# A change to a kernel

A Trainium2 kernel in raw Bass. Each change is traced through the code before it is run; then its result is given, and at the end why.

## The inputs

From the reference program:

~~~python
D_MODEL = 1024
BATCH = 1
SEQ = 256
DEPTH = 2
N_MIXERS = 2
N_HEADS = 8
HEAD_DIM = D_MODEL // N_HEADS
DIFF_HALF = HEAD_DIM // 2
MOBA_BLOCK = 256
MOBA_TOPK = 3
Q_BLOCK = 128
D_FF = -(-8 * D_MODEL // (3 * 256)) * 256
N_BUCKETS = 32
MAX_EXACT = N_BUCKETS // 2
MAX_DISTANCE = 2048
N_MOBA_LAYERS = (DEPTH + 1) // 2
N_DIFF_LAYERS = DEPTH // 2
RMS_EPS = 1e-6
NEG_INF = -1e30
DEPTH_2 = 1
N_MIXERS_2 = 3
CONF_CONV_WIDTH = 31
POOL_WINDOWS = (2, 4, 8, 16)
POOL_GROUPS = len(POOL_WINDOWS)
POOL_GROUP_DIM = D_MODEL // POOL_GROUPS
SHORT_CONV_WIDTH = 3
FFN_CONV_WIDTH = 3
D_FF_2 = 2816
LN_EPS = 1e-5
N_A = (DEPTH_2 + N_MIXERS_2 - 1) // N_MIXERS_2
N_B = (DEPTH_2 + N_MIXERS_2 - 2) // N_MIXERS_2
N_C = (DEPTH_2 + N_MIXERS_2 - 3) // N_MIXERS_2
_drawn_inputs = setup_inputs
def setup_inputs(seed=0):
    out = dict(first_inputs(seed))
    for name, value in second_inputs(seed + 1).items():
        if name != "x":
            out[name + "_2"] = value
    return out
def setup_inputs(seed=0):
    import zlib
    import numpy as np
    out = dict(_drawn_inputs(seed))
    spreads = {}
    factors = {'mod_b_2': 2.814,
     'norm_pre_mix_2': 5.671,
     'norm_post_mix_2': 6.04,
     'norm_pre_ffn_2': 4.676,
     'norm_post_ffn_2': 6.213,
     'a_pw1_b_2': 8.0,
     'a_dw_b_2': 7.641,
     'a_ln_g_2': 5.156,
     'a_ln_b_2': 8.0,
     'a_pw2_b_2': 8.0,
     'f_dw_b_2': 8.0}
    for name, (base, spread) in spreads.items():
        noise = np.random.default_rng([zlib.crc32(name.encode()), seed]).standard_normal(out[name].shape)
        drawn = base * np.exp(spread * noise) if base else spread * noise
        out[name] = __import__('jax').numpy.asarray(drawn.astype(out[name].dtype))
    for name, factor in factors.items():
        out[name] = (out[name] * factor).astype(out[name].dtype)
    return out
~~~

## The kernel

This version passes the check below. Parts that the changes do not touch are left out, as marked.

~~~python
from contextlib import ExitStack
import concourse.bass as bass
from concourse import mybir
F32 = mybir.dt.float32
F32R = mybir.dt.float32r
ALU = mybir.AluOpType
ACT = mybir.ActivationFunctionType
AX = mybir.AxisListType
P = 128
S = 256
D = 1024
H = 8
KT = D // P
TT = S // P
FT = 22
# ... lines 16 to 18 left out
EPS, LN_EPS = 1e-6, 1e-5
# ... lines 20 to 25 left out
LAST = 5
# ... lines 27 to 31 left out
USE = {0: (0, 0, 0, 0), 1: (4, 4, 4, 4), 2: (15, 15, 15, 4), 3: (19, 19, 19, 8),
# ... lines 33 to 37 left out
NI_A, NI_F, NI_C = H // 2, FT // 2, KT // 2
def build(nc, x, c, rel_bias, ada_w, ada_b, norm_g, moba_w_qkv, moba_w_o, diff_w_qkv, diff_w_o,
# ... lines 40 to 43 left out
    with ExitStack() as ctx:
        def sb(name, shape, dt=F32):
            return ctx.enter_context(nc.sbuf_tensor(name, shape, dt))
        def sem(name):
            return ctx.enter_context(nc.semaphore(name))
# ... lines 49 to 54 left out
        xt_eps = sb("xt", [P, TT, D + 1])
        xs_pad = sb("xs", [P, TT, D + 1])
# ... lines 57 to 73 left out
        Y = ctx.enter_context(nc.psum_tensor("Y", [P, 4, 512], F32))
        work = ctx.enter_context(nc.psum_tensor("work", [P, 4, 512], F32))
# ... lines 76 to 79 left out
        vv = mix[:, 512:1024].rearrange("p (t n) -> p t n", t=TT)
# ... lines 81 to 104 left out
        par_bank = [Y[:, 3, 0:PAR_ROWS[0]]]
        for bank, g0, g1 in ((1, 1, 4), (2, 4, 6)):
            for g in range(g0, g1):
                at = sum(PAR_ROWS[g0:g])
                par_bank.append(Y[:, bank, at:at + PAR_ROWS[g]])
        def x_parts(s, k0, k1):
            if s == 0 and k0 == 4:
                return Y[:, 2, :].rearrange("p (k n) -> p k n", k=2)
            banks, at = ((work, 0), (Y, 0), (Y, 2), (work, 2))[k0 // 2]
# ... lines 114 to 119 left out
        mod_bank = {s: Y[:, 3, :] if s == 0 else work[:, 3, :] for s in range(6)}
        ssx, rsx = small[:, 0:2], small[:, 4:6]
        msy, rsy = small[:, 8:10], small[:, 10:12]
        ssy = sb("ssy", [P, 2 * TT])
# ... lines 124 to 135 left out
        used = [sem(f"unit_multiplied{u}") for u in range(8)]
# ... lines 137 to 149 left out
        ssy_done, msy_done, rsy_done = sem("ssy_done"), sem("msy_done"), sem("rsy_done")
        xs_ready = sem("xs_ready")
        hT, h32v, h32a, hhi, hlo = sem("hT"), sem("h32v"), sem("h32a"), sem("h_hi_done"), sem("h_lo_done")
        x_ready, y_done, y_tmp = sem("x_ready"), sem("y_done"), sem("y_tmp")
# ... lines 154 to 179 left out
        def sweep(eng, peel, n, s, body):
# ... lines 181 to 186 left out
            elif end > peel:
# ... lines 188 to 201 left out
        def _(sp):
# ... lines 203 to 213 left out
            def unit(s, p, i, j):
# ... lines 215 to 217 left out
                elif s == 4:
# ... lines 219 to 221 left out
                load(2 * p + j, i + USE[s][p], src)
# ... lines 223 to 229 left out
            def first_block(b):
                for q in range(KT):
                    if b and q == 0:
                        sp.wait_ge(first_mm, 1)
                    elif b:
# ... lines 235 to 248 left out
            for s in range(LAST + 1):
                more = s < LAST
                if s in (0, 2):
                    def attention_loads(i, j):
                        if isinstance(i, int) and i == NI_A:
                            if more:
                                units(s + 1, (0, 1), 0, j)
                            unit(s, 3, i - 1, j)
                            if more:
# ... lines 258 to 266 left out
                    for i in range(1, NI_A):
                        attention_loads(i, 0)
                        attention_loads(i, 1)
                    attention_loads(NI_A, 0)
                    attention_loads(NI_A, 1)
                elif s == 4:
# ... lines 273 to 275 left out
                    if more:
                        units(5, (0, 1), 0, 0)
                        units(5, (0, 1), 0, 1)
                    pw2_pair(2, 2, USE[4][2] + 1)
                    pw2_pair(3, 3, USE[4][3] + 1)
                    if more:
                        units(5, (2,), 0, 0)
                        units(5, (2,), 0, 1)
                else:
                    def ffn_loads(i, j, odd=None):
# ... lines 286 to 288 left out
                        elif isinstance(i, int) and i <= 2:
# ... lines 290 to 298 left out
                        if not (isinstance(i, int) and i == NI_F):
                            units(s, (0, 1), i, j)
                        elif more:
# ... lines 302 to 305 left out
                    with sp.Fori(5, NI_F - 1, 2) as i:
# ... lines 307 to 309 left out
                    ffn_loads(NI_F, 0)
                    ffn_loads(NI_F, 1)
                    if more:
# ... lines 313 to 315 left out
                        else:
                            pw2_pair(0, 2, USE[4][2])
                            pw2_pair(1, 3, USE[4][3])
                        for q in range(4, KT):
                            ada_rows(s // 2 + 1, 2 * (NBLK - 2), q)
            for t in range(TT):
                sp.wait_ge(x_ready, 2 * LAST + t + 1)
                sp.dma_start(out[0, t * P:(t + 1) * P, :], xt[:, t, :]).then_inc(stored, 16)
            sp.wait_ge(stored, 16 * TT)
        @block.gpsimd
        def _(pool):
# ... lines 327 to 342 left out
            def rstd_y(s, t):
                c = slice(t, t + 1)
                pool.wait_ge(msy_done, 2 * s + t + 1)
                pool.tensor_tensor(rsy[:, c], msy[:, c], mhalf, ALU.pow).then_inc(rsy_done, 1)
            def channel_taps(T, j):
# ... lines 348 to 352 left out
                pool.tensor_scalar(taps[:, j, 0:CONV].rearrange("p (c t) -> p c t", t=1),
                                   adw[:, :, T:T + 1], 1.0, None, ALU.mult).then_inc(taps_ready, 1)
                pool.tensor_scalar(taps[:, j, CONV:CONV + 3].rearrange("p (c t) -> p c t", t=1),
                                   bias[:, :, T:T + 1], 1.0, None, ALU.mult).then_inc(taps_ready, 1)
                pool.tensor_scalar(taps[:, j, 36:36 + 2 * NP].rearrange("p (t w c) -> p t w c", t=1, w=2),
                                   tap_parts[:, T:T + 1, :, :], 1.0, None, ALU.mult).then_inc(taps_ready, 1)
# ... lines 359 to 364 left out
            pool.memset(eps2, 2 * EPS).then_inc(consts, 1)
            pool.memset(xt_eps[:, :, D:D + 1], (D * EPS) ** 0.5).then_inc(consts, 1)
            acc_init(2, 0, 2 * D, 6 * D)
            pool.wait_ge(consts, 5)
            for s in range(LAST + 1):
                for t in range(TT):
# ... lines 371 to 377 left out
                elif s in (1, 3):
# ... lines 379 to 391 left out
                if s == 2:
                    def head_rstd(i):
                        for at in range(2 * TT):
                            t = at % TT
                            pool.wait_ge(oss, i * 4 + at + 1)
                            pool.tensor_tensor(mso[:, t:t + 1], sso[:, t:t + 1], eps2, ALU.add).then_inc(oms, 1)
# ... lines 398 to 400 left out
                    with pool.Fori(0, NI_A) as i:
# ... lines 402 to 407 left out
                if s == 4:
# ... lines 409 to 411 left out
                    pool.tensor_tensor(ln_rs, ln_ms, mhalf.broadcast_to([P, TT]), ALU.pow).then_inc(lrs_done, 1)
                for t in range(TT):
                    rstd_y(s, t)
        @block.tensor
        def _(pe):
            def col_product(dst, u, n, early=None, before=None):
                pe.wait_ge(lo[u], n + 1)
                for k in range(KT):
                    if early is not None and (k % 2 == 0 or k == 1):
                        pe.wait_ge(hlo, h_parts_before(early) + (1, 2, 3, 0, 4, 0, 5)[k])
                    ws = slice(k * P, (k + 1) * P)
# ... lines 423 to 427 left out
                mm.then_inc(used[u], 1)
            def row_tile(a_h, a_l, u, n, t, first=False, end=False):
                pe.wait_ge(lo[u], n + 1)
                ts = slice(t * P, (t + 1) * P)
                parts = ((a_h, whi), (a_h, wlo), (a_l, whi))
                if end:
                    for f in range(2):
                        for m, (a, w) in enumerate(parts):
                            mm = pe.matmul(Y[:, 2 * t + f, :], a[:, ts], w[:, u, f * 512:(f + 1) * 512],
                                           start=False, stop=(m == 2))
                        mm.then_inc(*((used[u], 1) if t and f else (y_done, 1)))
                else:
                    for m, (a, w) in enumerate(parts):
                        for f in range(2):
                            mm = pe.matmul(Y[:, 2 * t + f, :], a[:, ts], w[:, u, f * 512:(f + 1) * 512],
                                           start=(first and m == 0), stop=False)
                    if t == TT - 1:
                        mm.then_inc(used[u], 1)
            def row_quarter(a_h, a_l, u, n, q, first=False):
                t, f = q // 2, q % 2
                pe.wait_ge(lo[u], n + 1)
                for m, (a, w) in enumerate(((a_h, whi), (a_h, wlo), (a_l, whi))):
                    mm = pe.matmul(Y[:, q, :], a[:, t * P:(t + 1) * P], w[:, u, f * 512:(f + 1) * 512],
# ... lines 451 to 481 left out
            def pre_norm(s):
# ... lines 483 to 485 left out
                for t in range(TT):
                    pe.wait_ge(xs_ready, 2 * s + t + 1)
                    for k in range(KT):
# ... lines 489 to 491 left out
                        if t == TT - 1:
# ... lines 493 to 499 left out
            def first_sums(b):
                for n in range(KT):
                    if n == 0 and b:
                        pe.wait_ge(first_half, 1)
                    elif n == 0 or (b and n == KT // 2):
# ... lines 505 to 520 left out
            pe.matmul(Y[0:H, 0, 0:REL], relt[:], onehot, start=True, stop=True).then_inc(rel_mm, 1)
# ... lines 522 to 530 left out
            def attention(s):
                hb, rb, nb, nb3 = HEADS[s], ROWS[s], USE[s][0], USE[s][3]
                def head_out_T(T, n):
                    pe.wait_ge(osn, (T - hb) * 2 + 2)
                    pe.wait_ge(v_ev, n)
                    for t in range(TT):
                        mm = pe.transpose(work[:, 1, S + t * P:S + (t + 1) * P], osc[:, t * P:(t + 1) * P], ident[:])
                    mm.then_inc(oT_mm, 1)
                def probs_T(T, more=True):
                    pe.wait_ge(p_done, T * 2 + 2)
                    pe.wait_ge(q_ev, (T + 2 if more else T + 1))
# ... lines 542 to 544 left out
                def head_values(i, j):
# ... lines 546 to 549 left out
                    v0, v1 = (vv[:, t, j * P:(j + 1) * P] for t in range(TT))
# ... lines 551 to 559 left out
                def scores(T):
# ... lines 561 to 565 left out
                    else:
                        need(pe, sb_done, (T - hb) * 2 + HEADS[2])
                        for g in range(2):
                            half = slice(g * 64, (g + 1) * 64)
# ... lines 570 to 574 left out
                def values(T, n):
# ... lines 576 to 580 left out
                    for t in range(TT):
                        ts = slice(t * P, (t + 1) * P)
                        for k in range(KT):
                            ws = slice(k * P, (k + 1) * P)
# ... lines 585 to 587 left out
                    mm.then_inc(used[5], 1)
# ... lines 589 to 598 left out
                def step(i, j):
# ... lines 600 to 602 left out
                    col_product(work[:, 0, 0:S], j, i + nb, s if n == 0 else None, used[4] if j else None)
# ... lines 604 to 621 left out
                for i in range(NI_A):
# ... lines 623 to 625 left out
                if s == 0:
                    probs_T(T - 1, more=False)
                    pe.wait_ge(sb_done, H)
                    pe.wait_ge(v_ev, NI_A)
                    mod_gate_a(0)
                    head_values(NI_A - 1, 1)
                    w_o(NI_A - 1, 0)
                else:
                    w_o(NI_A - 2, 1)
                    head_out_T(T - 2, T // 2)
                    probs_T(T - 1, more=False)
# ... lines 637 to 639 left out
                    head_values(NI_A - 1, 1)
                    w_o(NI_A - 1, 0)
                    head_out_T(T - 1, T // 2)
                    mod_gate_half(2 * D, GATE_BANK[2], 1).then_inc(mod_ga, 1)
                w_o(NI_A - 1, 1, end=True)
                pe.wait_ge(pT_ev, T)
                mod_next(s // 2)
            def gated(s):
                rb, fb, nb, nb2 = ROWS[s], STEPS[s], USE[s][0], USE[s][2]
# ... lines 649 to 651 left out
                def last_down(j, t):
                    pe.wait_ge(alo, rb + FT - 1 + j)
                    row_tile(a_hi[:, j, :], a_lo[:, j, :], 4 + j, NI_F - 1 + nb2, t, end=bool(j))
# ... lines 655 to 672 left out
                with pe.Fori(1, NI_F - 1) as i:
# ... lines 674 to 677 left out
                products(NI_F - 1, 0)
                down(NI_F - 2, 1)
                products(NI_F - 1, 1)
# ... lines 681 to 688 left out
            def conformer():
                nb, fb = USE[4][0], STEPS[4]
                def conv(i, j, half_way=None):
# ... lines 692 to 694 left out
                    for m in range(NP):
                        pe.wait_ge(diag_done, T * NP + (m + 1))
                        for n, (w, u) in enumerate(((0, u_hi), (0, u_lo), (1, u_hi))):
                            mm = pe.matmul(Y[:, j, 0:S], diag[w][:, m, :], u[:, j, m:m + S],
# ... lines 699 to 702 left out
                def mean_sum(t, first=False, end=False):
                    pe.wait_ge(conv_done, t + 1)
                    mm = pe.matmul(Y[:, 2, 0:S], ones[:], convT[:, bass.ds(t, 1), :].rearrange("p a n -> p (a n)"),
# ... lines 706 to 708 left out
                def step(i, j):
# ... lines 710 to 719 left out
                    elif not start:
# ... lines 721 to 723 left out
                def both(i, more):
# ... lines 725 to 730 left out
                def b2_bank(bank):
                    f = bank % 2
                    pe.matmul(Y[:, bank, :], ones[0:1, :], b2row[:, f * 512:(f + 1) * 512],
# ... lines 734 to 740 left out
                def square_sums(r, ks):
                    for t in range(TT):
# ... lines 743 to 755 left out
                for t in range(TT):
# ... lines 757 to 761 left out
                for ks, tiles in (((0,), (0, 1)), ((1,), (0, 1)), ((2,), (0, 1)), ((3,), (0, 1)),
                                  ((4, 5, 6, 7), (0,)), ((4, 5, 6, 7), (1,))):
                    for t in tiles:
                        for k in ks:
                            r, j = k // 2, k % 2
                            pe.wait_ge(p_lo, k + 1 if r == 0 else r + 2)
                            row_tile(h_hi[:, k, :], h_lo[:, k, :], 4 + 2 * (r % 2) + j,
                                     USE[4][2 + r % 2] + r // 2, t, end=(k == KT - 1))
                mod_next(2)
            for s in range(LAST + 1):
# ... lines 772 to 778 left out
                elif s == 4:
# ... lines 780 to 783 left out
        def _(act):
            def prep(u, n):
                act.wait_ge(ld[u], n * 16 + 16)
                need(act, used[u], n)
                act.activation(whi[:, u, :], raw[:, u, :], ACT.Copy).then_inc(hi[u], 1)
            def pre_stats(s):
                if s == 0:
                    act.wait_ge(consts, 5)
                for t in range(TT):
# ... lines 793 to 804 left out
            for t in range(TT):
# ... lines 806 to 826 left out
            for t in range(TT):
# ... lines 828 to 830 left out
            for bank, g0, g1 in ((1, 1, 4), (2, 4, 6)):
                n = sum(PAR_ROWS[g0:g1])
                act.wait_ge(par_T, g1)
                act.activation(cols[:, at:at + n], Y[:, bank, 0:n], ACT.Copy).then_inc(cols_ready, 1)
# ... lines 835 to 865 left out
            def post_norm(s, u, n):
                for t in range(TT):
                    for f in range(2):
                        b = 2 * t + f
                        if b < 3:
                            act.wait_ge(y_done, 3 * s + b + 1)
                        else:
                            act.wait_ge(used[u], n + 1)
                        act.activation(xs[:, t, f * 512:(f + 1) * 512], Y[:, b, :], ACT.Square, scale=D ** -0.5,
                                       accum_out=ssy[:, b:b + 1]).then_inc(ssy_done, 1)
            def attention(s):
                hb, rb, nb, nb3 = HEADS[s], ROWS[s], USE[s][0], USE[s][3]
# ... lines 878 to 882 left out
                def out_hi(i, j):
# ... lines 884 to 889 left out
                    need(act, used[6 + j], i + nb3)
                    act.activation(a_hi[:, j, :], src, ACT.Copy, scale=by).then_inc(ahi, 1)
                def squares(T):
                    act.wait_ge(ocp, T - hb + 1)
                    for t in range(TT):
# ... lines 895 to 897 left out
                def step(i, j):
# ... lines 899 to 901 left out
                    act.wait_ge(used[j], i + (nb + 1))
                    need(act, s_mm, T)
                    act.activation(qk[:, 0:S], work[:, 0, 0:S], ACT.Copy).then_inc(q_ev, 1)
                    act.wait_ge(used[2 + j], i + (nb + 1))
# ... lines 906 to 914 left out
                    elif not last:
# ... lines 916 to 929 left out
                    elif n:
                        prep(7 - j, (n - 1) // 2 + nb3)
                    if j == 0:
                        act.wait_ge(used[5], i + (nb + 1))
# ... lines 934 to 943 left out
                for i in range(NI_A):
# ... lines 945 to 947 left out
                if s == 2:
                    out_hi(NI_A - 1, 0)
                probs_T(T - 1)
                if s == 2:
                    prep(7, NI_A - 1 + nb3)
                    squares(T - 1)
                out_hi(NI_A - 1, 1)
            def gated(s):
                rb, fb, nb, nb2 = ROWS[s], STEPS[s], USE[s][0], USE[s][2]
                gate = gate_of[s]
                def step(i, j, more):
# ... lines 959 to 962 left out
                    act.wait_ge(used[j], i + (nb + 1))
                    if not start:
                        act.wait_ge(act_done, F - 1)
                    if s == 5:
# ... lines 967 to 969 left out
                        if more:
# ... lines 971 to 973 left out
                    else:
                        act.activation(gate[:, j, :], work[:, 2 * j, 0:S], ACT.Silu).then_inc(gate_done, 1)
                        if more:
                            prep(j, i + (nb + 1))
                    last = isinstance(i, int) and i == NI_F - 1 and j == 1
                    if more and not last:
                        prep(2 + j, i + (nb + 1))
                    act.wait_ge(act_done, F + 1)
                    need(act, used[4 + j], i + nb2)
                    act.activation(a_hi[:, j, :], act32[:, j, :], ACT.Copy).then_inc(ahi, 1)
                    if more and last:
                        prep(2 + j, i + (nb + 1))
                def both(i, more):
                    step(i, 0, more)
                    step(i, 1, more)
                sweep(act, 1, NI_F, s, both)
            def conformer():
                nb, fb = USE[4][0], STEPS[4]
                gate = gate_of[4]
                for j in range(2):
                    act.wait_ge(used[6 + j], USE[4][3])
                def step(i, j, more):
# ... lines 996 to 1007 left out
                    if more:
# ... lines 1009 to 1012 left out
                    act.wait_ge(used[2 + j], i + (nb + 1))
# ... lines 1014 to 1017 left out
                    if more:
# ... lines 1019 to 1025 left out
                def both(i, more):
                    step(i, 0, more)
                    step(i, 1, more)
# ... lines 1029 to 1034 left out
                for j in range(2):
                    prep(6 + j, USE[4][3])
# ... lines 1037 to 1041 left out
                for n, ks in enumerate(((0,), (1,), (2, 3), (4, 5), (6, 7))):
# ... lines 1043 to 1048 left out
                    hs = slice(ks[0], ks[-1] + 1)
                    act.activation(h_hi[:, hs, :], convT[:, hs, :], ACT.Copy).then_inc(p_hi, 1)
                for p in (2, 3):
                    for j in range(2):
                        prep(2 * p + j, USE[4][p] + 1)
            for s in range(LAST + 1):
# ... lines 1055 to 1058 left out
                if s in (1, 3):
                    prep(1, USE[s][0])
                    prep(3, USE[s][1])
                    prep(5, USE[s][2])
                else:
                    for j in range(2):
                        prep(4 + j, USE[s][2])
# ... lines 1066 to 1069 left out
                if s in (0, 2):
                    attention(s)
                    post_norm(s, 7, USE[s][3] + NI_A - 1)
                elif s == 4:
                    conformer()
                    post_norm(s, 7, USE[4][3] + 1)
                else:
                    gated(s)
                    post_norm(s, 5, USE[s][2] + NI_F - 1)
        @block.vector
        def _(dve):
            def prep(u, n):
                dve.wait_ge(hi[u], n + 1)
                dve.tensor_tensor(wlo[:, u, :], raw[:, u, :], whi[:, u, :].bitcast(F32),
                                  ALU.subtract).then_inc(lo[u], 1)
            def gemv_step(layer, b2, q):
# ... lines 1086 to 1090 left out
                dve.scalar_tensor_tensor(at, ada_raw[:, q % 4, :], csil[:, ccol:ccol + 1], at,
                                         ALU.mult, ALU.add).then_inc(gemv, 1)
            def first_step(b, q):
                dve.wait_ge(first_ld(q), 16 * (b + 1))
                at, w, by = acc[:, b * D:(b + 1) * D], first_raw(q), csil[:, q:q + 1]
                if q == 1:
                    dve.tensor_scalar(at, w, by, None, ALU.mult).then_inc(gemv, 2)
                    return
                dve.wait_ge(gemv, b * 8 + q)
                if b and q == KT - 1:
                    for lo_c, hi_c, done in ((0, HALF, first_half), (HALF, D, gemv)):
                        dve.scalar_tensor_tensor(at[:, lo_c:hi_c], w[:, lo_c:hi_c], by, at[:, lo_c:hi_c], ALU.mult,
                                                 ALU.add).then_inc(done, 1)
                else:
                    dve.scalar_tensor_tensor(at, w, by, at, ALU.mult, ALU.add).then_inc(gemv, 1)
            def gemv_start(n):
                dve.wait_ge(acc_bias[n - 1], 16)
            def columns(s):
                dve.wait_ge(mod_cols, s + 1)
                dve.wait_ge(cols_ready, 2)
                dve.scalar_tensor_tensor(colA[:], mod_bank[s][:, KT:2 * KT], 1.0,
                                         cols[:, NORM + KT * s:NORM + KT * (s + 1)], ALU.add, ALU.mult)
                dve.tensor_copy(colB[:], mod_bank[s][:, 0:KT]).then_inc(mod_cols_used, 1)
            def pre_norm(s):
                if s:
                    for t in range(TT):
                        dve.wait_ge(rsx_done, 2 * s + t + 1)
                        dve.tensor_scalar(xs[:, t, :], xt[:, t, :], rsx[:, t:t + 1], None,
                                          ALU.mult).then_inc(xs_ready, 1)
                        if t == 0:
                            columns(s)
                else:
                    columns(s)
                dve.wait_ge(mod_cols_used, s + 1)
                def scaled(k):
                    dve.wait_ge(hT, KT * s + k + 1)
                    bank = x_bank(s, k)
                    dve.tensor_scalar(bank, bank, colA[:, k:k + 1], colB[:, k:k + 1], ALU.mult,
                                      ALU.add).then_inc(h32v, 1)
                def low(k0, k1, n):
                    dve.wait_ge(hhi, h_parts_before(s) + n)
                    dve.tensor_tensor(h_lo[:, k0:k1, :], x_parts(s, k0, k1), h_hi[:, k0:k1, :].bitcast(F32),
                                      ALU.subtract).then_inc(hlo, 1)
                scaled(0)
                scaled(1)
                low(0, 1, 1)
                scaled(3)
                low(1, 2, 2)
                scaled(4)
                low(2, 4, 3)
                scaled(7)
                low(4, 6, 4)
                low(6, 8, 5)
            dve.wait_ge(csil_ready, 1)
            for b in range(FIRST):
                for q in range(1, KT):
                    first_step(b, q)
                if b == 0:
                    dve.wait_ge(rel_mm, 1)
                    dve.tensor_tensor(relrow, Y[0:H, 0, 0:REL], relrow, ALU.add).then_inc(rel_row, 1)
            prep(0, 0)
            def gate_a(s):
                dve.wait_ge(mod_ga, s // 2 + 1)
                dve.wait_ge(gain_loaded, 32 * (s // 2 + 1))
                b = GATE_BANK[s]
                dve.tensor_tensor(Ga[:], work[:, b:b + 2, :].rearrange("p a b -> p (a b)"), Ga[:],
                                  ALU.mult).then_inc(mod_ga_used, 1)
            def gate_f(s):
                dve.wait_ge(mod_gf, s // 2 + 1)
# ... lines 1160 to 1183 stand in the diff
                    R = i * 2 + (rb + j)
                    dve.wait_ge(ahi, R + 1)
                    high = a_hi[:, j, :].bitcast(F32)
                    if s == 0:
                        dve.tensor_tensor(a_lo[:, j, :], work[:, 3, 0:S], high, ALU.subtract).then_inc(alo, 1)
                    else:
                        dve.scalar_tensor_tensor(a_lo[:, j, :], work[:, 1, S:2 * S], subg, high, ALU.mult,
                                                 ALU.subtract).then_inc(alo, 1)
                def copy_out(T):
                    dve.wait_ge(pv_mm, T + 1)
                    dve.tensor_copy(oraw, work[:, 1, 0:S]).then_inc(ocp, 1)
                def norm_out(T):
                    for t in range(TT):
                        dve.wait_ge(ors, (T - hb) * 2 + (t + 1))
                        dve.wait_ge(ocp, T - hb + 1)
                        dve.tensor_scalar(osc[:, t * P:(t + 1) * P], oraw[:, t * P:(t + 1) * P],
                                          rso[:, t:t + 1], None, ALU.mult).then_inc(osn, 1)
                def softmax(T, h, biased, between):
                    ng = 1 if s == 0 else 2
                    n1 = (T - hb) * ng + (0 if s == 0 else HEADS[2])
                    dve.wait_ge(s_mm, T + 1)
                    need(dve, pT_mm, T)
                    for g in range(ng):
                        dve.scalar_tensor_tensor(pr[:, g, ::-1], work[:, 2 + g, 3 * P - 1::-1], scale_of[s],
                                                 head_bias[:, bass.ds(h, 1), :].rearrange("p a n -> p (a n)"),
                                                 ALU.mult, ALU.add).then_inc(sb_done, 1)
                    if biased:
                        biased()
                    dve.wait_ge(sb_done, n1 + ng)
                    for q, (a, b) in enumerate(((0, P), (P, 3 * P))):
                        dve.tensor_reduce(mmax[:, q * ng:(q + 1) * ng], pr[:, 0:ng, a:b], AX.X,
                                          ALU.max).then_inc(mx_done, 1)
                    dve.wait_ge(mx_done, T * 2 + 2)
                    dve.tensor_scalar(mneg[:, 0:2 * ng], mmax[:, 0:2 * ng], -1.0, None,
                                      ALU.mult).then_inc(ng_done, 1)
                    between()
                    n2 = (T - hb) * (2 * ng) + (0 if s == 0 else 2 * HEADS[2])
                    dve.wait_ge(ex_done, n2 + 2 * ng)
                    dve.reciprocal(mrec[:, 0:2 * ng], msum[:, 0:2 * ng]).then_inc(rc_done, 1)
                    dve.wait_ge(rc_done, T + 1)
                    if s == 0:
                        for q, (a, b) in enumerate(((0, P), (P, 3 * P))):
                            dve.tensor_scalar(pr[:, 0, a:b], pr[:, 0, a:b], mrec[:, q:q + 1], None,
                                              ALU.mult).then_inc(p_done, 1)
                        return
                    n3 = (T - hb) * 3
                    dve.tensor_scalar(lrec, mrec.rearrange("p (q g) -> p q g", g=2)[:, :, 1], lamf[:, 0:1], None,
                                      ALU.mult).then_inc(dif_seq, 1)
                    dve.wait_ge(dif_seq, n3 + 1)
                    for q, (a, b) in enumerate(((0, P), (P, 3 * P))):
                        dve.tensor_scalar(pr[:, 1, a:b], pr[:, 1, a:b], lrec[:, q:q + 1], None,
                                          ALU.mult).then_inc(dif_seq, 1)
                    for q, (a, b) in enumerate(((0, P), (P, 3 * P))):
                        dve.wait_ge(dif_seq, n3 + 2 + q)
                        dve.scalar_tensor_tensor(pr[:, 0, a:b], pr[:, 0, a:b], mrec[:, 2 * q:2 * q + 1],
                                                 pr[:, 1, a:b], ALU.mult, ALU.subtract).then_inc(p_done, 1)
                def first_attention_step(i, j):
# ... lines 1241 to 1245 left out
                    def between():
# ... lines 1247 to 1250 left out
                        elif n:
# ... lines 1252 to 1294 left out
                for i in range(NI_A):
# ... lines 1296 to 1301 left out
                if s == 0:
                    gemv_step(0, 2 * 4, 6)
                    out_lo(NI_A - 1, 1)
                    gate_a(0)
                    gemv_step(0, 2 * 4, 7)
                else:
                    out_lo(NI_A - 1, 0)
                    copy_out(T - 1)
                    prep(7, NI_A - 1 + nb3)
                    norm_out(T - 1)
                    out_lo(NI_A - 1, 1)
                    gate_a(2)
            def lam_and_gain():
                dve.wait_ge(lam_loaded, 16)
                lam = lam_in.rearrange("p (a b n) -> p a b n", a=2, b=2)
                dve.tensor_tensor(lam_pr.rearrange("p (a n) -> p a n", a=2), lam[:, :, 0, :], lam[:, :, 1, :],
                                  ALU.mult).then_inc(lam_seq, 1)
                dve.wait_ge(lam_seq, 1)
                dve.tensor_reduce(lamv, lam_pr.rearrange("p (a n) -> p a n", a=2), AX.X, ALU.add).then_inc(lam_seq, 1)
# ... lines 1321 to 1323 left out
                dve.tensor_scalar(lamf[:, 0:1], lamf[:, 1:2], LAMBDA_INIT, None, ALU.add).then_inc(lam_seq, 1)
                dve.tensor_scalar(subg, cols[:, SUB:SUB + 1], (1.0 - LAMBDA_INIT) * 2 ** 0.5, None, ALU.mult).then_inc(lam_seq, 1)
                dve.wait_ge(lam_seq, 5)
            def gated(s):
                rb, fb, nb, nb2 = ROWS[s], STEPS[s], USE[s][0], USE[s][2]
                gate = gate_of[s]
                fdw = cols[:, FDW:FDW + 8 * FT].rearrange("p (a g t) -> p a g t", a=4, g=2)
                def step(i, j, more, odd):
# ... lines 1332 to 1334 left out
                    def sums(q):
# ... lines 1336 to 1338 left out
                        elif isinstance(i, int) and i < 2:
                            gemv_step(s // 2, 2 * NBLK - 2, 4 * i + 2 * j + q)
                        else:
                            gemv_step(s // 2 + 1, i - (2 + odd), 4 * odd + 2 * j + q)
                    def low():
                        dve.wait_ge(ahi, i * 2 + (rb + j + 1))
                        dve.wait_ge(act_done, F + 1)
                        dve.tensor_tensor(a_lo[:, j, :], act32[:, j, :], a_hi[:, j, :].bitcast(F32),
                                          ALU.subtract).then_inc(alo, 1)
                    last = isinstance(i, int) and i == NI_F - 1 and j == 1
                    if s == 5:
                        dve.tensor_scalar(taps[:, j, 0:8].rearrange("p (a g t) -> p a g t", a=4, g=2),
                                          fdw[:, :, :, bass.ds(i * 2 + j, 1)], 1.0, None,
                                          ALU.mult).then_inc(taps_ready, 1)
                    late_sums = s < 5 and start and j == 0
                    if not late_sums:
                        sums(0)
                    if not start:
                        prep(4 + j, i + nb2)
                    if s == 5:
                        g, u = work[:, 2 * j, :], work[:, 2 * j + 1, :]
                        gt, ut = gate[:, j, :], act32[:, j, :]
                        dve.wait_ge(taps_ready, t1 + 3 * KT)
                        dve.wait_ge(cv_g0, t1)
                        dve.scalar_tensor_tensor(gt[:, 1:S], g[:, 0:S - 1], taps[:, j, 2:3], gt[:, 1:S],
                                                 ALU.mult, ALU.add).then_inc(cv_seq, 1)
                        lead = start and j == 0
                        if more and not lead:
                            prep(j, i + (nb + 1))
                        n = i * 6 + 3 * j
                        dve.wait_ge(cv_seq, n + 1)
                        dve.scalar_tensor_tensor(gt[:, 2:S], g[:, 0:S - 2], taps[:, j, 0:1], gt[:, 2:S],
                                                 ALU.mult, ALU.add).then_inc(cv_g, 1)
                        dve.wait_ge(used[2 + j], i + (nb + 1))
                        dve.tensor_scalar(ut, u[:, 0:S], taps[:, j, 5:6], taps[:, j, 7:8], ALU.mult,
                                          ALU.add).then_inc(cv_seq, 1)
                        dve.wait_ge(cv_seq, n + 2)
                        dve.scalar_tensor_tensor(ut[:, 1:S], u[:, 0:S - 1], taps[:, j, 3:4], ut[:, 1:S],
                                                 ALU.mult, ALU.add).then_inc(cv_seq, 1)
                        dve.wait_ge(cv_seq, n + 3)
                        dve.scalar_tensor_tensor(ut[:, 2:S], u[:, 0:S - 2], taps[:, j, 1:2], ut[:, 2:S],
                                                 ALU.mult, ALU.add).then_inc(cv_u, 1)
                        dve.wait_ge(cv_u, t1)
                        dve.wait_ge(gate_done, F + 1)
                        dve.tensor_tensor(ut, ut, gt, ALU.mult).then_inc(act_done, 1)
                        if more and not lead:
                            prep(2 + j, i + (nb + 1))
                    else:
                        if more:
                            prep(j, i + (nb + 1))
                        if last:
                            sums(1)
                        dve.wait_ge(used[2 + j], i + (nb + 1))
                        dve.wait_ge(gate_done, F + 1)
                        dve.tensor_tensor(act32[:, j, :], work[:, 2 * j + 1, 0:S], gate[:, j, :],
# ... lines 1394 to 1400 stand in the diff
                    if s == 5 or not last:
                        low()
                    if late_sums:
                        for q in range(2):
                            sums(q)
                    if s == 5 and lead:
                        prep(j, i + (nb + 1))
                        prep(2 + j, i + (nb + 1))
                def both(i, more, odd=0):
                    step(i, 0, more, odd)
                    step(i, 1, more, odd)
                gemv_start(s + 1)
                if s == 5:
                    sweep(dve, 5, NI_F, s, both)
                else:
                    both(0, True)
                    both(1, True)
                    gemv_start(s + 2)
                    with dve.Fori(2, NI_F - 2, 2) as i:
                        for odd in range(2):
                            both(i + odd, True, odd)
                    both(NI_F - 1, True)
                gate_f(s)
            def conformer():
                nb, fb = USE[4][0], STEPS[4]
                gate = gate_of[4]
                dve.memset(upad[:, :, 0:CONV - 1], 0.0).then_inc(pad_zero, 1)
                dve.wait_ge(pad_zero, 1)
                def combine(i, j):
                    T = i * 2 + j
                    dve.wait_ge(diag_used, T * NP + NP)
                    dve.wait_ge(part_done, T + 1)
                    dve.tensor_tensor(convT[:, bass.ds(T, 1), :].rearrange("p a n -> p (a n)"),
                                      Y[:, j, 0:S], part[:, j, :], ALU.add).then_inc(conv_done, 1)
                def step(i, j, more):
                    start = isinstance(i, int) and i == 0
                    last = isinstance(i, int) and i == NI_C - 1
                    T = i * 2 + j
                    F = T + fb
                    def low():
                        dve.wait_ge(uhi, T + 1)
                        dve.tensor_tensor(u_lo[:, j, :], u, u_hi[:, j, :].bitcast(F32), ALU.subtract).then_inc(ulo, 1)
                    if more:
                        prep(j, i + (nb + 1))
                    dve.wait_ge(taps_ready, i * 6 + (3 * j + 3))
                    dve.wait_ge(gate_done, F + 1)
                    u = upad[:, j, :]
                    dve.scalar_tensor_tensor(u[:, CONV - 1:PADW], work[:, 2 * j, 0:S], taps[:, j, 31:32],
                                             gate[:, j, :], ALU.add, ALU.mult).then_inc(act_done, 1)
                    if more:
                        prep(2 + j, i + (nb + 1))
                    dve.wait_ge(act_done, F + 1)
# ... lines 1453 to 1457 left out
                    for c, m in enumerate(range(NP, CONV)):
# ... lines 1459 to 1462 left out
                        if c == 0:
                            v = dve.tensor_scalar(sums, u[:, m:m + S], w, taps[:, j, 33:34], ALU.mult, ALU.add)
                        elif c == 1:
                            v = dve.tensor_scalar(sums, u[:, m:m + S], w, None, ALU.mult)
                        else:
                            dve.wait_ge(tap_seq, n + (c - 1))
                            v = dve.scalar_tensor_tensor(sums, u[:, m:m + S], w, sums, ALU.mult, ALU.add)
# ... lines 1470 to 1472 left out
                    elif not j and not start:
                        combine(i - 1, 1)
                    dve.wait_ge(tap_seq, n + (CONV - NP))
                    dve.tensor_tensor(part[:, j, :], cacc[:, 0, :], cacc[:, 1, :], ALU.add).then_inc(part_done, 1)
                def both(i, more):
                    step(i, 0, more)
                    step(i, 1, more)
# ... lines 1480 to 1486 left out
                for r in range(4):
                    pair = convT[:, 2 * r:2 * r + 2, :]
                    dve.scalar_tensor_tensor(pair, Y[:, 2, 0:S].unsqueeze(1).broadcast_to([P, 2, S]), -1.0 / D, pair,
                                             ALU.mult, ALU.add).then_inc(d_done, 1)
                folded = ln_squares[1]
                for r in (2, 3):
                    dve.wait_ge(sq_done, r + 1)
                    need(dve, fold_done, r - 2)
                    dve.tensor_tensor(folded, folded, ln_squares[r], ALU.add).then_inc(fold_done, 1)
                dve.wait_ge(fold_done, 2)
                dve.tensor_tensor(folded[:, 0, :], folded[:, 0, :], folded[:, 1, :], ALU.add).then_inc(fold_done, 1)
                dve.wait_ge(var_mm, 1)
                dve.tensor_scalar(ln_ms, work[:, 2:4, 0], 1.0 / D, LN_EPS, ALU.mult, ALU.add).then_inc(lms_done, 1)
                groups = ((0,), (1,), (2, 3), (4, 5), (6, 7))
                def scale_group(n):
                    hs = slice(groups[n][0], groups[n][-1] + 1)
                    rows = len(groups[n])
                    dve.tensor_tensor(convT[:, hs, :], convT[:, hs, :],
                                      work[:, 3, 0:S].unsqueeze(1).broadcast_to([P, rows, S]),
                                      ALU.mult).then_inc(z_done, 1)
                def low_group(n):
                    hs = slice(groups[n][0], groups[n][-1] + 1)
                    dve.wait_ge(p_hi, n + 1)
                    dve.tensor_tensor(h_lo[:, hs, :], convT[:, hs, :], h_hi[:, hs, :].bitcast(F32),
                                      ALU.subtract).then_inc(p_lo, 1)
                dve.wait_ge(lrs_mm, 1)
                for n in range(3):
                    scale_group(n)
                low_group(0)
                scale_group(3)
                low_group(1)
                scale_group(4)
                prep(6, USE[4][3])
                low_group(2)
                prep(7, USE[4][3])
                low_group(3)
                low_group(4)
                prep(1, NI_C + nb)
                prep(3, NI_C + nb)
                gate_a(4)
                for p in (2, 3):
                    for j in range(2):
                        prep(2 * p + j, USE[4][p] + 1)
                for q in range(4, KT):
                    gemv_step(2, 2 * (NBLK - 2), q)
            for s in range(LAST + 1):
                pre_norm(s)
                if s == 0:
                    for u in (2, 1, 3):
                        prep(u, 0)
                if s in (1, 3):
                    prep(1, USE[s][0])
                    prep(3, USE[s][1])
                    prep(5, USE[s][2])
# ... lines 1541 to 1546 stand in the diff
                    dve.tensor_tensor(tap_lo, adw, tap_hi, ALU.subtract).then_inc(tlo, 1)
                if s in (0, 2):
                    if s == 0:
                        lam_and_gain()
# ... lines 1551 to 1563 stand in the diff
    buckets, exact, far = 32, 16, 2048
    rel = np.arange(REL) - (REL - S)
    n = np.maximum(rel, 0)
    nf = np.maximum(n, 1).astype(np.float32)
    large = exact + (np.log(nf / np.float32(exact)) / np.float32(math.log(far / exact))
                     * np.float32(buckets - exact)).astype(np.int32)
    bucket = np.where(n < exact, n, np.minimum(large, buckets - 1))
    onehot = ((np.arange(buckets)[:, None] == bucket[None, :]) & (rel >= 0)).astype(np.float32)
    fill = np.broadcast_to(np.where(rel >= 0, 0.0, -1e30).astype(np.float32), (H, REL))
    return np.ascontiguousarray(onehot), np.ascontiguousarray(fill)
_INS = ["x", "c", "rel_bias", "ada_w", "ada_b", "norm_g", "moba_w_qkv", "moba_w_o", "diff_w_qkv",
        "diff_w_o", "diff_lambda", "diff_subln_g", "ffn_w_in", "ffn_w_out", "c_2", "mod_w_2", "mod_b_2",
        "norm_pre_mix_2", "norm_post_mix_2", "norm_pre_ffn_2", "norm_post_ffn_2", "a_pw1_w_2",
        "a_pw1_b_2", "a_dw_w_2", "a_dw_b_2", "a_ln_g_2", "a_ln_b_2", "a_pw2_w_2", "a_pw2_b_2",
        "f_up_w_2", "f_dw_w_2", "f_dw_b_2", "f_down_w_2"]
def kernel(**inputs):
    import numpy as np
    import concourse.bacc as bacc
    from concourse.bass_utils import run_bass_kernel_spmd
    nc = bacc.Bacc("TRN2", target_bir_lowering=False, num_devices=1)
    arrays, args = {}, []
    given = {name: np.ascontiguousarray(inputs[name]) for name in _INS}
    given["bucket_onehot"], given["causal_fill"] = relative_constants()
    for name, a in given.items():
        arrays[f"in_{name}"] = a
        args.append(nc.dram_tensor(f"in_{name}", a.shape, mybir.dt.from_np(a.dtype), kind="ExternalInput").ap())
    out = nc.dram_tensor("out", (1, S, D), F32, kind="ExternalOutput").ap()
    build(nc, *args, out)
    r = run_bass_kernel_spmd(nc, [arrays], core_ids=[0])
    return r.results[0]["out"]
~~~

## The check

Each version is built for the chip and then run in the instruction-level simulator with its race detector on. The run must end, and the outputs must be finite and agree with the reference within bounds. A version can fail by a data race, a semaphore race, a deadlock, NaN or inf, wrong values, a read of memory that it has not written, or a refusal by the build. The simulator fills memory that was never written with NaN and refuses most reads of bytes that still belong to an earlier tile. The race detector takes semaphore waits and drains, with what follows from them, as order. Queue order serves between TensorE's matmuls and transposes, except in the row-tile case below; on another engine it does not order a compute instruction's write after an earlier compute instruction's read, whatever the distance. It also counts as data races, when nothing orders them, two engines on one PSUM bank and 32-partition quadrant, reads included; two matmuls from different row tiles of one tiling mode into one bank and quadrant; and two Pool instructions in which different Q7 cores both read or both write the same 16 partitions, the cores being counted from each operand's start partition. A wait on an engine's compute instruction covers its earlier compute instructions. Most reads of SBUF or PSUM bytes last written under another tensor's name are refused, padding included.

## Change 1, to the kernel above

~~~diff
--- before.py
+++ after.py
@@ -1160,24 +1160,37 @@
                 b = GATE_BANK[s]
                 dve.tensor_tensor(Gf[:], work[:, b:b + 2, :].rearrange("p a b -> p (a b)"), Gf[:],
                                   ALU.mult).then_inc(mod_gf_used, 1)
-            def post_norm(s):
+            def post_norm(s, u, n):
                 G, G_used = (Ga, mod_ga_used) if s % 2 == 0 else (Gf, mod_gf_used)
                 dve.wait_ge(G_used, s // 2 + 1)
                 if s == 0:
                     dve.wait_ge(x_loaded, 32)
-                for t in range(TT):
-                    for f in range(2):
-                        b, fs = 2 * t + f, slice(f * 512, (f + 1) * 512)
-                        dve.wait_ge(ssy_done, 4 * s + b + 1)
-                        if f:
-                            dve.scalar_tensor_tensor(msy[:, t:t + 1], ssy[:, b - 1:b], EPS, ssy[:, b:b + 1], ALU.add,
-                                                     ALU.add).then_inc(msy_done, 1)
-                        dve.tensor_tensor(Y[:, b, :], Y[:, b, :], G[:, fs], ALU.mult).then_inc(y_tmp, 1)
+                def gated_bank(b):
+                    t, f = b // 2, b % 2
+                    if b < 3:
+                        dve.wait_ge(y_done, 3 * s + b + 1)
+                    else:
+                        dve.wait_ge(used[u], n + 1)
+                    dve.tensor_tensor((work, Y)[t][:, f, :], Y[:, b, :], G[:, f * 512:(f + 1) * 512],
+                                      ALU.mult).then_inc(y_tmp, 1)
+                def mean_square(t):
+                    dve.wait_ge(ssy_done, 4 * s + 2 * t + 2)
+                    dve.scalar_tensor_tensor(msy[:, t:t + 1], ssy[:, 2 * t:2 * t + 1], EPS, ssy[:, 2 * t + 1:2 * t + 2],
+                                             ALU.add, ALU.add).then_inc(msy_done, 1)
+                def update(t):
                     dve.wait_ge(y_tmp, 4 * s + 2 * t + 2)
                     dve.wait_ge(rsy_done, 2 * s + t + 1)
-                    yG = Y[:, 2 * t:2 * t + 2, :].rearrange("p f n -> p (f n)")
+                    yG = (work, Y)[t][:, 0:2, :].rearrange("p f n -> p (f n)")
                     dve.scalar_tensor_tensor(xt[:, t, :], yG, rsy[:, t:t + 1], xt[:, t, :], ALU.mult,
                                              ALU.add).then_inc(x_ready, 1)
+                gated_bank(0)
+                gated_bank(1)
+                mean_square(0)
+                gated_bank(2)
+                update(0)
+                mean_square(1)
+                gated_bank(3)
+                update(1)
             def attention(s):
                 hb, rb, nb, nb3 = HEADS[s], ROWS[s], USE[s][0], USE[s][3]
                 def out_lo(i, j):
@@ -1394,7 +1407,7 @@
                                           ALU.mult).then_inc(act_done, 1)
                         if last:
                             low()
-                        if more:
+                        elif more:
                             prep(2 + j, i + (nb + 1))
                         if not (late_sums or last):
                             sums(1)
@@ -1541,6 +1554,8 @@
                 else:
                     for j in range(2):
                         prep(4 + j, USE[s][2])
+                    if s in (2, 4):
+                        prep(3, USE[s][1])
                 if s == 3:
                     dve.wait_ge(thi, 1)
                     adw = cols[:, ADW:ADW + CONV * KT].rearrange("p (c t) -> p t c", t=KT)
@@ -1551,13 +1566,13 @@
                         dve.wait_ge(bias_loaded, 32)
                         gemv_start(2)
                     attention(s)
-                    post_norm(s)
+                    post_norm(s, 7, USE[s][3] + NI_A - 1)
                 elif s == 4:
                     conformer()
-                    post_norm(s)
+                    post_norm(s, 7, USE[4][3] + 1)
                 else:
                     gated(s)
-                    post_norm(s)
+                    post_norm(s, 5, USE[s][2] + NI_F - 1)
 def relative_constants():
     import math
     import numpy as np
~~~

### Trace

1. The diff, in order.
 - Vector `post_norm` gains `u, n`. The multiply of Y bank b by G now waits on `y_done` or `used[u]` in place of `ssy_done`. Its output moves to `work` banks 0-1 for t=0 and to Y banks 0-1 for t=1. The mean square waits once per t. `update` reads `work[:, 0:2]` or `Y[:, 0:2]`.
 - `gated.step`: `if more` becomes `elif more`, so the last half-step loses its `prep(3, ...)` on the Vector engine.
 - Main loop: for s in (2, 4), `prep(3, USE[s][1])` is added after `prep(4)` and `prep(5)`.
 - Three call sites pass the slot and the use number.

2. Counts of the moved prep. For s=1, the last half-step has i=10, j=1, with `NI_F` = 22 // 2 = 11 and `USE[1][1]` = 4. The removed call was `prep(3, 10 + 4 + 1)` = `prep(3, 15)`. The added call at s=2 is `prep(3, USE[2][1])` = `prep(3, 15)`. One `lo[3]` increment leaves and one with the same number arrives. For s=3, `USE[3][1]` = 19 gives 10 + 19 + 1 = 30. The row for `USE[4]` is left out, but the same continuation of slot 3 is what the old call supplied. For s=5 the code takes the other branch and is untouched.

3. Does the late prep leave anyone waiting for ever? It waits on `hi[3]` reaching n + 1. ScalarE still does `if more and last: prep(2 + j, i + (nb + 1))` inside its own `gated`, before its `post_norm`, so `hi[3]` does not depend on Vector's `lo[3]` there. The Vector queue then runs `post_norm(1)` and `pre_norm(2)` first. Their printed waits are on ssy, rsy, hT and hhi, none of which names `lo[3]`. TensorE needs `lo[3]` for slot 3's product in the next attention, behind pre-norm. The loader's wait inside `load` is left out, but slot 3's data for use 15 is already loaded before `hi[3]`, and the next load of that slot belongs to a later use. No cycle appears in the printed lines.

4. Does anything change for `sums(1)` in the last half-step? `last` true already ran `sums(1)` earlier and skips it after. `low()` still runs once, since `if s == 5 or not last` excludes it for s=1 and 3. The `alo` count is unchanged.

5. Semaphore counts in the new `post_norm`, s=0. The order is bank 0 (`y_done` >= 1), bank 1 (`y_done` >= 2), mean_square(0) (`ssy_done` >= 2, `msy_done` to 1), bank 2 (`y_done` >= 3), update(0) (`y_tmp` >= 2, `rsy_done` >= 1), mean_square(1) (`ssy_done` >= 4), bank 3 (`used[7]` >= n + 1), update(1) (`y_tmp` >= 4, `rsy_done` >= 2). TensorE in `row_tile(..., end=True)` gives `y_done` for banks 0, 1, 2 and `used[u]` for bank 3, so three per sublayer. At s=1 the thresholds are 4, 5, 6 and at s=5 they are 16, 17, 18. All are reachable. `used[7]` for s=0 has n = `USE[0][3] + NI_A - 1` = 3, hence >= 4, the same threshold ScalarE uses.

6. Overwrites inside the new layout. Bank 2's product goes to Y bank 0. Is Y bank 0 still needed? Vector's own read of it in bank 0's product comes earlier, but on Vector queue order does not order a write after an earlier read. The intervening `mean_square(0)` waits only on ScalarE. The read by bank 0's product belongs to an instruction that increments `y_tmp`, and no `y_tmp` wait precedes bank 2's product; `update(0)` with `y_tmp` >= 2 comes after it. So Y bank 0 is written by the product of bank 2 with no wait covering the product of bank 0, which read it. Under the checker's rule for engines other than TensorE this is another unordered pair. Bank 3's product writes Y bank 1 after `update(0)` waited for `y_tmp` >= 2, so that one is covered.

7. ScalarE against that same write: Square of banks 0 and 1 completes before `ssy_done` reaches 2, and `mean_square(0)` waits for 4s + 2. The write to Y bank 0 therefore cannot land under a ScalarE read of bank 0. That part closes.

8. ScalarE against Vector on one bank. ScalarE's `post_norm` does `act.wait_ge(y_done, 3 * s + b + 1)` and then `act.activation(xs[...], Y[:, b, :], ACT.Square, ...)`. The new Vector code does `dve.wait_ge(y_done, 3 * s + b + 1)` and then reads `Y[:, b, :]`. For s=0, b=0 both engines are released by `y_done` = 1 and both stream Y bank 0, partitions 0-127. Is there another order? The only link from ScalarE's Square to Vector is `ssy_done`, first waited for in `mean_square(0)`, after bank 0's and bank 1's products. In the other direction ScalarE waits for nothing of Vector's: `y_tmp` is not in its code. The removed `dve.wait_ge(ssy_done, 4 * s + b + 1)` was exactly the order.

9. The rule for that pair: the Trainium skill's page "PSUM — Partial Sum Buffer" says that ScalarE and VectorE reading one bank and 32-partition quadrant at once raises a collision, reads against reads included, and can return wrong data. The check counts it as a data race too. The same holds for b=1 (`y_done` >= 2) and for b=2 (`y_done` >= 3, while `mean_square(0)` guarantees only `ssy_done` 2). For b=3, `mean_square(1)` has waited for `ssy_done` 4, so bank 3 closes.

10. `work` banks 0-1 as targets. At s=0, Vector writes `work[:, 0]` and `work[:, 1]`; earlier users include the q copies, with gate sums in `GATE_BANK`, whose values are left out. The last `used[7]` or `y_done` wait implies the earlier TensorE work is complete. What `mod_next` writes afterwards in `work` is left out, so no verdict is taken there. Operands are legal: VectorE takes one PSUM tensor and G or `xt` from SBUF, fp32 output in PSUM.

11. Weighing. The prep move balances and reaches its thresholds, and the new waits in `post_norm` all complete. The values would agree if the simulator ran them without collision, since each product is finished before `update`. The unordered ScalarE and Vector reads of Y banks 0, 1 and 2 occur in the first sublayer, and no printed wait separates them on any schedule; the unwaited overwrite of Y bank 0 adds to it. The forecast is a data race in the `post_norm` of s=0.

Verdict before the run: it fails with a data race (chance of passing: 4 in 100).

### Result

The version failed with a data race.

~~~text
PsumBankConflict: PSUM bank conflict (core 0): Activation READ(Y) and the earlier DVE READ(Y) both use PSUM bank 0, partitions 0-31, and nothing orders them: the earlier instruction is DVE instruction #158 and engine Activation is only synchronized with DVE instructions through #155.
Prior Instruction I-7570 : DVE TensorTensor wait:S[y_done]>=1 out=[dt.float32@work_set:[[2048, 128], [1, 512]]] in=[dt.float32@Y_set:[[2048, 128], [1, 512]], dt.float32@Ga_set:[[1024, 128], [1, 512]]] op=AluOpType.mult  update:S[y_tmp]++1
Current Instruction I-5961 : ACT Activation wait:S[y_done]>=1 out=[dt.float32@xs_set:[[2050, 128], [1, 512]], dt.float32@ssy_set:[[4, 128], [1, 1]]] in=[dt.float32@Y_set:[[2048, 128], [1, 512]], 0, 0.03125, 0] func=ActivationFunctionType.Square  update:S[ssy_done]++1
~~~

## Trying a fix

Step 8 found this: with `y_done` at 1, DVE's multiply #158 and ScalarE's Square both read Y bank 0, partitions 0-31, while Activation is synchronized only through DVE #155. Banks 1 and 2 share it. The repair must order each Square before its product, and also mend step 6's unwaited overwrite of Y bank 0.

~~~diff
--- before.py
+++ after.py
@@ -1169,7 +1169,9 @@
                     t, f = b // 2, b % 2
                     if b < 3:
-                        dve.wait_ge(y_done, 3 * s + b + 1)
+                        dve.wait_ge(ssy_done, 4 * s + b + 1)
                     else:
                         dve.wait_ge(used[u], n + 1)
+                    if t:
+                        dve.wait_ge(y_tmp, 4 * s + b - 1)
                     dve.tensor_tensor((work, Y)[t][:, f, :], Y[:, b, :], G[:, f * 512:(f + 1) * 512],
                                       ALU.mult).then_inc(y_tmp, 1)
~~~

Each `ssy_done` wait orders Square b, and the TensorE work it awaited, before product b; bank 3 already follows `mean_square(1)`. The `y_tmp` waits, 4s + 1 and 4s + 2, protect Y banks 0 and 1 from the later products, and both counts come from earlier products, so no cycle arises. The remaining risk is the new use of `work` banks 0-1 beside `mod_next`, whose lines are left out, and the loader around the moved prep. A pass is more likely than not. Chance of passing: 80 in 100.

The patched version passed the check.

The pass confirms the patched orders in the simulator; the patched version was not run on a chip. The try says that the repair must put each Square before its product; the rule on the bank asks only that the two be ordered, either way, and the patch takes the order that the kernel had before. The patch cures the fault and keeps the `work` and Y targets and the moved prep. It gives up starting products 0 to 2 on `y_done`, beside or ahead of the Square. For bank 3 the added `y_tmp` wait repeats what `update(0)` already awaited. The overwrite of Y bank 0 had no run of its own, so the need for that wait is not proven by a run.

## Why change 1 failed

The rule comes from the message and the check: two engines on one PSUM bank and 32-partition quadrant must be ordered, reads included. Before the change, the wait on `ssy_done` for each bank put the Square first.

The second rule is the check's too: on Vector, queue order does not order a write after an earlier read. The old product was written in place, so no later product overwrote another's source.

A chip would be exposed to the conflict too: the Trainium skill's page "PSUM — Partial Sum Buffer" reports collision errors and mostly wrong data for overlapping ScalarE and VectorE reads.

The trace in hindsight. The forecast was right. Steps 8 and 9 decided it, by the lost `ssy_done` order.

Step 3 is false in "Their printed waits are on ssy, rsy, hT and hhi": they also include `y_done`, `used[u]`, `y_tmp`, `G_used`, `rsx_done`, `mod_cols`, `cols_ready` and `mod_cols_used`. None is `lo[3]`, so its conclusion stands. Its remark on slot 3's next load rests on left-out loader lines; step 2 leaves `USE[4]` open, and step 10 leaves the `work` banks open. The patched version keeps the moved prep and the `work` targets, and its pass settles those points for the simulator.

Step 6's second fault, bank 2's product overwriting Y bank 0, follows from the check's rule, but no message named it. The patched version orders that write with a `y_tmp` wait.

To carry over. When a Vector wait on ScalarE's completion is replaced by a wait on the TensorE signal that also releases ScalarE, check whether both engines then touch one PSUM bank and quadrant, even if both only read. When an in-place output moves to another bank, check also which earlier Vector read of that bank needs a wait.
